# A change to a kernel

A Trainium2 kernel in Tile. Each change is traced through the code before it is run; then its result is given, and at the end why.

## The inputs

From the reference program:

~~~python
D_MODEL = 1024
BATCH = 1
SEQ = 512
DEPTH = 1
CTX_LEN = 256
GRID_W = 64
S5_WIDTH = 512
S5_GROUP = 16
S5_GROUPS = S5_WIDTH // S5_GROUP
S5_STATE = 64
S5_STEP_MIN = 1e-3
S5_STEP_MAX = 1e-1
N_DIR = 2
CONV_WIDTH = 512
CONV_K = 31
N_BRANCHES = 2
OFF_CONV = S5_WIDTH
OFF_GATE = S5_WIDTH + 2 * CONV_WIDTH
IN_COLS = OFF_GATE + N_BRANCHES * D_MODEL
N_GROUPS = 4
EXPERTS_PER_GROUP = 8
N_EXPERTS = N_GROUPS * EXPERTS_PER_GROUP
TOP_K = 2
D_EXPERT = D_MODEL // 4
N_MOD = 6
NORM_EPS = 1e-6
kernel_name = 'hybrid_s5_conformer_hmoe_dit'
~~~

## The kernel

This version passes the check below. Parts that the changes do not touch are left out, as marked.

~~~python
import math
from contextlib import ExitStack
import concourse.bass as bass
import concourse.tile as tile
from concourse import mybir
from concourse._compat import with_exitstack
from concourse.masks import make_identity
F32 = mybir.dt.float32
F32R = mybir.dt.float32r
BF16 = mybir.dt.bfloat16
I32 = mybir.dt.int32
AF = mybir.ActivationFunctionType
# ... lines 13 to 29 left out
):
    nc = tc.nc
    V, S, G, T, SY = nc.vector, nc.scalar, nc.gpsimd, nc.tensor, nc.sync
    D = 1024
    L, LC = 512, 256
    NL = L + LC
    KD = D // 128
    NG, PS5, CH = 32, 64, 16
    TC = 8
    NCH = 128
    GB = 4
# ... lines 41 to 45 left out
        if dbg is not None and name in dbg:
            SY.dma_start(out=dbg[name], in_=ap)
    const = ctx.enter_context(tc.tile_pool(name="const", bufs=1))
    dram = ctx.enter_context(tc.tile_pool(name="dram", bufs=1, space=DRAM))
    wp = ctx.enter_context(tc.tile_pool(name="wp", bufs=3))
    modp = ctx.enter_context(tc.tile_pool(name="modp", bufs=1))
# ... lines 52 to 61 left out
    def ps_mm(name, p=128):
        return ps.tile([p, 512], F32, tag="mm", name=name, bufs=4)
    def ps_s5(name, p=128):
        return ps.tile([p, 512], F32, tag="s5", name=name, bufs=2)
    def ps_tp(name, p=128):
        return ps.tile([p, 512], F32, tag="tp", name=name, bufs=2)
    def wpair(q, shape, name):
        if q % 4 == 3:
            return [wp.tile([128] + shape, F32R, tag="wx", name=name + t, bufs=2) for t in ("_h", "_l")]
        return [wp.tile([128] + shape, F32R, tag=t, name=name + t, bufs=3) for t in ("wh", "wl")]
    def wraw(name):
        return wp.tile([128, 2048], F32, tag="wr", name=name, bufs=2)
# ... lines 74 to 76 left out
        V.tensor_tensor(o, a, b, op=op)
# ... lines 78 to 81 left out
    ident = const.tile([128, 128], F32, name="ident")
# ... lines 83 to 93 left out
    SY.dma_start(out=cr[0:8], in_=c[0].rearrange("(k p) -> k p", p=128))
    SY.dma_start(out=cr[8:16], in_=c_ctx.rearrange("(k p) -> k p", p=128))
# ... lines 96 to 100 left out
    s5m = s5stack.enter_context(tc.tile_pool(name="s5m", bufs=1, side="right"))
    par = s5stack.enter_context(tc.tile_pool(name="par", bufs=2, side="right"))
# ... lines 103 to 105 left out
        S.dma_start(out=stp[64 * d:64 * d + 64, :], in_=s5_log_step[0, d:d + 1, :].to_broadcast([64, 32]))
    for i, src in enumerate((s5_lam_re, s5_lam_im)):
        S.dma_start(out=lam_n[:, i, :].rearrange("g (d p) -> g d p", d=2), in_=src[0].rearrange("d g p -> g d p"))
    for nm, src, n in (("b_ada", b_ada[0][0:2048], 16), ("g_mix", g_mix[0], 8), ("conv_b", conv_b[0], 4),
                       ("ln_g", conv_ln_g[0], 4), ("ln_b", conv_ln_b[0], 4)):
# ... lines 111 to 127 left out
        SY.dma_start(out=xt[:, 2 * h:2 * h + 2], in_=x[0, 256 * h:256 * h + 256].rearrange("(i p) d -> p i d", p=128))
    wur = []
    def load_wu(i):
        raw = modp.tile([128, KD, 256], F32, tag=("ch", "cl")[i], name="wur")
        SY.dma_start(out=raw, in_=w_in[0][:, 256 * i:256 * i + 256].rearrange("(k p) n -> p k n", p=128))
# ... lines 133 to 139 left out
        SY.dma_start(out=ctok[i], in_=ctx_in[0, 128 * i:128 * i + 128])
    load_wu(1)
    braws, craws = [], []
    for i, (bs, cs_) in enumerate(((s5_b_re, s5_c_re), (s5_b_im, s5_c_im))):
        braw = s5m.tile([64, 1024], F32, tag=("ys", "braw")[i], name="braw", bufs=1)
        SY.dma_start(out=braw, in_=bs[0].rearrange("d g p c -> (d g) (p c)"))
# ... lines 146 to 155 left out
        SY.dma_start(out=dcol[32 * g:32 * g + CH], in_=s5_d[0].rearrange("(b g c) -> g c b", c=CH, g=GB)[g])
# ... lines 157 to 179 left out
        V.tensor_reduce(out=sel32.unsqueeze(2), in_=ident.rearrange("p (c s) -> p s c", c=4), axis=mybir.AxisListType.X, op=ALU.add)
# ... lines 181 to 196 left out
            junk = wp.tile([128, 1024], F32, tag="wh", name="junk", bufs=3)
# ... lines 198 to 215 left out
    def ada_mod(j, n, mrow, ps_=ps_s5):
# ... lines 217 to 221 left out
        if j > 7:
            hs = slice(j - 8, j - 8 + n)
# ... lines 224 to 255 left out
        S.activation(rho8, h1, AF.Exp, scale=8.0)
        V.tensor_tensor(th, lam[:, 1, :], stp, op=ALU.mult)
        V.tensor_scalar(kk, th, 1.0 / TWO_PI, MAGIC, op0=ALU.mult, op1=ALU.add)
        V.tensor_scalar(kk, kk, MAGIC, None, op0=ALU.subtract)
# ... lines 260 to 263 left out
        S.activation(h1, th, AF.Sin, scale=0.5)
        V.tensor_scalar(fr, th, 8.0 / TWO_PI, None, op0=ALU.mult)
        V.tensor_scalar(kk, fr, MAGIC, MAGIC, op0=ALU.add, op1=ALU.subtract)
        V.tensor_tensor(fr, fr, kk, op=ALU.subtract)
        V.tensor_copy(frh, fr)
        V.tensor_tensor(frl, fr, frh.bitcast(F32), op=ALU.subtract)
        V.tensor_tensor(h1, h1, h1, op=ALU.mult)
# ... lines 271 to 281 left out
    def s5_turn():
        for h in range(2):
            hs = slice(16 * h, 16 * h + 16)
# ... lines 285 to 307 left out
        V.tensor_tensor(den, den, t1, op=ALU.add)
# ... lines 309 to 330 left out
        T.matmul(acc, lhsT=wh, rhs=ah, start=start, stop=False)
        T.matmul(acc, lhsT=wh, rhs=al, start=False, stop=False)
        T.matmul(acc, lhsT=wl, rhs=ah, start=False, stop=stop)
    def split(hi, lo, raw):
        S.activation(hi, raw, AF.Copy)
        V.tensor_tensor(lo, raw, hi.bitcast(F32), op=ALU.subtract)
    def wunit(raw, name, q=0):
        hi, lo = wpair(q, list(raw.shape[1:]), name)
# ... lines 339 to 342 left out
        SY.dma_start(out=raw, in_=w[:, c0:c0 + n].rearrange("(k p) n -> p k n", p=128))
# ... lines 344 to 361 left out
    with tc.manual_schedule(engines={mybir.EngineType.PE, mybir.EngineType.Activation, mybir.EngineType.DVE, mybir.EngineType.Pool}):
# ... lines 363 to 382 left out
    ch_ = modp.tile([128, KD, LC], F32R, tag="ch", name="ch_h")
    cl_ = modp.tile([128, KD, LC], F32R, tag="cl", name="ch_l")
    par_r, vbs = {}, {}
    def s5_vb(b):
        gs = slice(GB * b, GB * b + GB)
# ... lines 388 to 397 left out
    def s5_pa(b):
        gs = slice(GB * b, GB * b + GB)
# ... lines 400 to 405 left out
        V.tensor_scalar(tb2, sin, MAGIC, MAGIC, op0=ALU.add, op1=ALU.subtract)
        V.tensor_tensor(sin, sin, tb2, op=ALU.subtract)
        r["cos"], r["sin"] = cos, sin
        cl = [par.tile([128, GB, 9, CH], F32, tag=f"cl{i}", name=f"cl{i}") for i in range(2)]
# ... lines 410 to 422 left out
    def s5_bd(b):
        gs = slice(GB * b, GB * b + GB)
# ... lines 425 to 428 left out
        S.activation(cos, sin, AF.Sin, scale=math.pi)
        S.activation(sin, sin, AF.Sin, scale=2 * PI_IN)
        S.activation(cos, cos, AF.Square)
        c1, c2, cb = -2.0, 1.0, ones[:, 0:1]
        V.tensor_scalar(cos, cos, c1, c2, op0=ALU.mult, op1=ALU.add)
# ... lines 434 to 444 left out
    def s5_pk(b):
        r = par_r[b]
        cl = r["cl"]
# ... lines 448 to 453 left out
        ks = par.tile([128, 16, CH], F32, tag="ks", name="ks", bufs=1)
# ... lines 455 to 459 left out
        SY.dma_start(out=kd[b], in_=ks[:, 0:15])
        m = par.tile([128, GB, 128], F32, tag="m", name="m")
        for g in range(GB):
            src = bass.AP(kd.tensor, kd.offset + (128 * b + 32 * g) * 15 * CH, [[15 * CH, CH], [CH, TC], [1, TC * CH]])
# ... lines 464 to 472 left out
        S.activation(hf, pl_, AF.Identity, scale=gsc[:, k, 0:1], bias=mod[:, k, 0:1])
# ... lines 474 to 483 left out
    def ux_part(k, j):
        wh, wl = (a[:, k, :] for a in wu[j])
        mm3(pu[j], wh, wl, hh[:, k, :], hl[:, k, :], k == 0, k == KD - 1)
    def uc_part(k, j):
        wh, wl = (a[:, k, :] for a in wu[j])
        pcx = puc[j // 2][:, j % 2, :]
        T.matmul(pcx, lhsT=wh, rhs=ch_[:, k, :], start=(k == 0 and j % 2 == 0), stop=False, skip_group_check=True)
        T.matmul(pcx, lhsT=wh, rhs=cl_[:, k, :], start=False, stop=False, skip_group_check=True)
        T.matmul(pcx, lhsT=wl, rhs=ch_[:, k, :], start=False, stop=(k == KD - 1), skip_group_check=True)
# ... lines 493 to 496 left out
        S.dma_start(out=ybuf.rearrange("(p a) d -> p a d", p=64)[:, 4 * j:4 * j + 4], in_=zero.unsqueeze(1).to_broadcast([64, 4, D]))
    MANM = {mybir.EngineType.PE, mybir.EngineType.Activation}
    with tc.manual_schedule(engines=MANM):
# ... lines 500 to 539 left out
        SY.dma_start(out=ud[j], in_=ub)
# ... lines 541 to 546 left out
    def s5_in(b):
# ... lines 548 to 550 left out
        for i in range(2):
            for g in range(GB):
                for d in range(2):
                    T.matmul(pv[i][64 * d:64 * d + 64, g, :], lhsT=r["vt"][i][:, g, 64 * d:64 * d + 64], rhs=ut[:, g, ::1 - 2 * d], start=True, stop=True, skip_group_check=True)
# ... lines 555 to 561 left out
        ett('V')(a3, a3, a4, ALU.subtract)
# ... lines 563 to 567 left out
        for i, src in enumerate((a1, a3)):
            V.tensor_tensor_scan(so[i], rhf, src, 0.0, op0=ALU.mult, op1=ALU.add)
        st = [s5m.tile([128, GB, 64], F32, tag="sst", name=f"st{i}", bufs=4) for i in range(2)]
# ... lines 571 to 573 left out
        V.tensor_tensor(b1, sv[0], co, op=ALU.mult)
        V.tensor_tensor(b2, sv[1], si, op=ALU.mult)
        V.tensor_tensor(b3_, sv[0], si, op=ALU.mult)
        V.tensor_tensor(b4, sv[1], co, op=ALU.mult)
        for d in range(2):
            h = slice(64 * d, 64 * d + 64)
            ett('V')(st[0][h, :, ::1 - 2 * d], b1[h], b2[h], ALU.subtract)
            ett('G')(st[1][h, :, ::1 - 2 * d], b3_[h], b4[h], ALU.add)
        return ut, st
    def s5_read(b, ut, st):
        r = par_r.pop(b)
        pyt = ps_mm("py").rearrange("p (g n) -> p g n", g=GB)
        py = [pyt[64 * (g % 2):64 * (g % 2) + 64, g // 2, :] for g in range(GB)]
        for g2 in range(0, GB, 2):
            for i in range(2):
                for g in (g2, g2 + 1):
                    T.matmul(py[g], lhsT=st[i][:, g, :], rhs=r["cl"][i][:, g, 0:8, :].rearrange("p q h -> p (q h)"),
                             start=(i == 0), stop=False, skip_group_check=True)
            for g in (g2, g2 + 1):
                T.matmul(py[g], lhsT=ut[:, g, 32:96], rhs=r["m"][:, g, :], start=False, stop=True, skip_group_check=True)
        if b % 2 == 0:
            ysb.append(s5m.tile([64, TC, 128], F32, tag="ys", name="ys", bufs=1))
# ... lines 596 to 600 left out
    def s5_out(j):
        pt = ps_tp("pt")
        for t in range(TC):
            T.transpose(pt[:, 64 * t:64 * t + 64], ysb[j][:, t, :], ident[0:64, 0:64])
        y = sm.tile([128, L], F32, tag="yt", name="yt", bufs=1)
        S.activation(y.rearrange("p (c t) -> p c t", t=TC), pt.rearrange("p (t c) -> p c t", t=TC), AF.Copy)
        S.activation(yh[:, j, :], y, AF.Copy)
        V.tensor_tensor(yl[:, j, :], y, yh.bitcast(F32)[:, j, :], op=ALU.subtract)
    vp = [modp.tile([128, 2, ROWS, PADW], F32, tag=t, name=f"vp{t}") for t in ("ch", "cl")]
# ... lines 610 to 622 left out
    def z_split(t):
        if t < len(zt):
            c0, i, _ = zt[t]
            raw = zraw[c0][:, :, 128 * i:128 * i + 128]
            zu[t] = wpair(0, list(raw.shape[1:]), "zu")
            S.activation(zu[t][0], raw, AF.Copy)
            (G if t in ZPOOL else V).tensor_tensor(zu[t][1], raw, zu[t][0].bitcast(F32), op=ALU.subtract)
    def z_tile(t):
# ... lines 631 to 634 left out
        acc = ps_mm("zp")
        for k in range(KD):
            mm3(acc, w[0][:, k, :], w[1][:, k, :], hh[:, k, :], hl[:, k, :], k == 0, k == KD - 1)
        if kind == "a":
            zp.append(acc)
            return
        sg = t2k("sg")
        S.activation(sg, acc, AF.Sigmoid)
        if kind == "b":
            jb = t // 4
            V.scalar_tensor_tensor(vp[jb][:, i, :, HALF:HALF + RW], sg.rearrange("p (r t) -> p r t", r=ROWS), 0.0,
                                   zp.pop().rearrange("p (r t) -> p r t", r=ROWS), op0=ALU.add, op1=ALU.mult)
            conv_taps(2 * jb + i)
        else:
            SY.dma_start(out=gd[2 * kind + i], in_=sg)
# ... lines 650 to 654 left out
    def conv_taps(j):
        src = vp[j // 2][:, j % 2]
        dst = cacc[j // 2][:, j % 2, :].rearrange("p (r t) -> p r t", r=ROWS)
        e = V
        taps.append(lambda: e.tensor_scalar(dst, src[:, :, 0:RW], cwt[:, j, 0:1], col("conv_b", j), op0=ALU.mult, op1=ALU.add))
        for k in range(1, TAPS):
            taps.append(lambda k=k: e.scalar_tensor_tensor(dst, src[:, :, k:k + RW], cwt[:, j, k:k + 1], dst, op0=ALU.mult, op1=ALU.add))
# ... lines 662 to 666 left out
    def ada_load(m):
        if m < 32:
            n, q = divmod(m, 4)
            araw[m] = wp.tile([128, 2, 512], F32, tag="wx", name="wa3", bufs=2)
            SY.dma_start(out=araw[m], in_=w_ada[0][256 * q:256 * q + 256, 2048 + 512 * n:2560 + 512 * n].rearrange("(k p) n -> p k n", p=128))
    def ada_step(m):
# ... lines 673 to 677 left out
        if n in ADA_PE:
            pm = ps_tp("pma")
# ... lines 680 to 689 left out
        for i in range(2):
            k = 2 * q + i
            S.activation(raw[:, i], raw[:, i], AF.Copy, scale=condz[:, k, 8:9])
# ... lines 693 to 695 left out
    def ada_sum(n):
# ... lines 697 to 701 left out
        SY.dma_start(out=bg, in_=rows2(b_ada[0, 2048 + 512 * n:2560 + 512 * n]))
        pr = ps_tp("padr")
        T.matmul(pr[0:np_, 0:w], lhsT=lh, rhs=a[:, 0:w], start=True, stop=True)
        V.tensor_tensor(bg, pr[0:np_, 0:w], bg, op=ALU.add)
        if n in (4, 5):
            gf = t2k("adg", p=np_)[:, 0:w]
            SY.dma_start(out=gf, in_=rows2(g_ffn[0, 512 * (n - 4):512 * (n - 4) + 512]))
            V.scalar_tensor_tensor(bg, bg, 1.0, gf, op0=ALU.add, op1=ALU.mult)
        SY.dma_start(out=rows2(adr[n]), in_=bg)
    def gate_load(ct):
        t = t2k("gl")
        SY.dma_start(out=t, in_=gd[ct])
        return t
    at = [0]
    def ada(n):
        for _ in range(n):
            if at[0] % 4 == 2 and 2 < at[0] <= 32 + 2:
                ada_sum((at[0] - 2) // 4 - 1)
            if at[0] < 32:
                ada_step(at[0])
            at[0] += 1
# ... lines 723 to 729 left out
    with tc.manual_schedule(engines=MANM):
# ... lines 731 to 739 left out
        MID = {"R": lambda b: s5_read(b, *inp.pop(b)), "U": lambda b: s5_ut(b + 2), "P": lambda b: if_(s5_pa, b + 2), "a": lambda b: ada(1),
               "A": lambda b: zt_(3 * b + 3), "B": lambda b: zt_(3 * b + 4), "C": lambda b: zt_(3 * b + 5),
               "O": lambda b: s5_out(b // 2) if b % 2 else None, "D": lambda b: if_(s5_bd, b + 2), "b": lambda b: if_(s5_pv, b + 2),
# ... lines 743 to 760 left out
    e1 = ctx.enter_context(tc.tile_pool(name="e1", bufs=3, reuse_waits="tile"))
    NE, NGR = 32, 4
    NLG = 8 + NE
    NT = L // 128
    U32 = mybir.dt.uint32
    mz = ctx.enter_context(tc.tile_pool(name="mz", bufs=1, reuse_waits="tile"))
    wr_t = mz.tile([128, KD, NLG], F32, name="wr_t")
    G.memset(wr_t, 0.0)
    SY.dma_start(out=wr_t[:, :, 0:4], in_=w_route_group[0].rearrange("(k p) n -> p k n", p=128))
    SY.dma_start(out=wr_t[:, :, 8:NLG], in_=w_route_expert[0].rearrange("(k p) n -> p k n", p=128))
    br_t = mz.tile([128, NLG], F32, name="br_t")
    G.memset(br_t, -3.0e38)
    SY.dma_start(out=br_t[:, 0:4], in_=b_route_group[0:1, :].to_broadcast([128, 4]))
    SY.dma_start(out=br_t[:, 8:NLG], in_=b_route_expert[0:1, :].to_broadcast([128, 32]))
# ... lines 775 to 786 left out
    h2d = dram.tile([L, D], F32, name="h2d")
    x1d = dram.tile([L, D], F32, name="x1d")
# ... lines 789 to 793 left out
    ex = mz.tile([128, NT, 2], F32, name="ex")
    rk = mz.tile([128, NT, 2], F32, name="rk")
    ab = mz.tile([128, NT, 3, NE], BF16, name="ab")
    oh = mz.tile([128, NT, 2, 128], BF16, name="oh")
    rv = mz.tile([128, NT, 2, 2, NE], BF16, name="rv")
    e3 = ctx.enter_context(tc.tile_pool(name="e3", bufs=4, reuse_waits="tile"))
# ... lines 800 to 807 stand in the diff
        if j < 7:
# ... lines 809 to 834 stand in the diff
    post = poststack.enter_context(tc.tile_pool(name="post", bufs=1, side="right", reuse_waits="tile"))
    pmu = ps_tp("pmu")
    for j in range(4):
        T.matmul(pmu, lhsT=ones, rhs=cacc[j // 2][:, j % 2], start=(j == 0), stop=(j == 3))
    mu = t2k("mu")
    S.activation(mu, pmu, AF.Copy, scale=1.0 / 512.0)
    pvr = ps_tp("pvr")
    for j in range(4):
        cj = cacc[j // 2][:, j % 2]
        V.tensor_tensor(cj, cj, mu, op=ALU.subtract)
        sq = t2k("sq")
        S.activation(sq, cj, AF.Square)
        T.matmul(pvr, lhsT=ones, rhs=sq, start=(j == 0), stop=(j == 3))
    rs = t2k("rs")
    S.activation(rs, pvr, AF.Sqrt, bias=eps, scale=1.0 / 512.0)
    V.reciprocal(rs, rs)
    for j in range(4):
        cj = cacc[j // 2][:, j % 2]
        V.tensor_tensor(cj, cj, rs, op=ALU.mult)
        S.activation(cj, cj, AF.Silu, scale=col("ln_g", j), bias=col("ln_b", j))
    mh = post.tile([128, 8, L], F32R, tag="mh", name="mh")
    ml = post.tile([128, 8, L], F32R, tag="ml", name="ml")
    for jb in range(2):
        raw = wraw("wglu").rearrange("p (a k n) -> p a k n", a=2, k=4)
        for a in range(2):
            SY.dma_start(out=raw[:, a], in_=w_glu[0][:, 512 * a + 256 * jb:512 * a + 256 * jb + 256].rearrange("(k p) n -> p k n", p=128))
        u = [wunit(raw[:, a], f"glu{a}") for a in range(2)]
        for i in range(2):
            ada(1)
            pq = []
            for a in range(2):
                p_ = ps_mm("pglu")
                for k in range(4):
                    mm3(p_, u[a][0][:, k, 128 * i:128 * i + 128], u[a][1][:, k, 128 * i:128 * i + 128], yh[:, k, :], yl[:, k, :], k == 0, k == 3)
                pq.append(p_)
            sg = t2k("sgl")
            one, hf_ = 1.0, 0.5
            S.activation(sg, pq[1], AF.Tanh, scale=0.5)
            V.scalar_tensor_tensor(sg, sg, one, pq[0], op0=ALU.add, op1=ALU.mult)
            S.activation(gl_[0][:, 2 * jb + i, :], sg, AF.Copy, scale=hf_)
            V.scalar_tensor_tensor(gl_[1][:, 2 * jb + i, :], sg, hf_, gl_[0].bitcast(F32)[:, 2 * jb + i, :], op0=ALU.mult, op1=ALU.subtract)
    cy = xp.tile([128, 2, 4, L], F32R, tag="x16", name="cy")
    for j in range(4):
        cj = cacc[j // 2][:, j % 2]
        S.activation(cy[:, 0, j, :], cj, AF.Copy)
        V.tensor_tensor(cy[:, 1, j, :], cj, cy.bitcast(F32)[:, 0, j, :], op=ALU.subtract)
    acc = [modp.tile([128, 2048], F32, tag=t, name=f"acc_{t}") for t in ("ch", "cl")]
    def mod_load(h, r):
        SY.dma_start(out=acc[h][:, 1024 * r:1024 * r + 1024], in_=adr[4 * h + 2 * r:4 * h + 2 * r + 2].rearrange("(o n) d -> o (n d)", o=1).to_broadcast([128, 1024]))
# ... lines 884 to 886 left out
    for jb in range(2):
        ua, ub_ = [], []
        raws = [wload(nm, w[0], 512 * jb, k=4, n=512) for nm, w in (("wao", w_a_out), ("wbo", w_b_out))]
        for q in range(2):
            for raw, lst in zip(raws, (ua, ub_)):
                lst.append(wunit(raw[:, :, 256 * q:256 * q + 256], f"wab{q}"))
        for i in range(4):
# ... lines 894 to 896 left out
            for u, ah, al in ((ua, gl_[0], gl_[1]), (ub_, cy[:, 0], cy[:, 1])):
                p_ = ps_mm("pab")
                w_h, w_l = u[i // 2]
                c0 = 128 * (i % 2)
                for k in range(4):
                    mm3(p_, w_h[:, k, c0:c0 + 128], w_l[:, k, c0:c0 + 128], ah[:, k, :], al[:, k, :], k == 0, k == 3)
                pq.append(p_)
# ... lines 904 to 908 left out
            S.activation(mh[:, ct, :], m1, AF.Copy, scale=hf_)
            V.scalar_tensor_tensor(ml[:, ct, :], m1, hf_, mh.bitcast(F32)[:, ct, :], op0=ALU.mult, op1=ALU.subtract)
    ada(35 - at[0])
    for h, r in ((0, 1), (1, 0)):
        mod_load(h, r)
    def logits(plog, src, hf):
        ph = ps_tp("ph")
        for k in range(4):
            T.transpose(ph[:, 128 * k:128 * k + 128], src[:, 128 * k:128 * k + 128], ident)
        ht = t2k("ht")
        S.activation(ht, ph, AF.Copy)
        for k in range(4):
            T.matmul(plog[:, 0:NLG], lhsT=ht[:, 128 * k:128 * k + 128], rhs=wr_t[:, 4 * hf + k, :], start=(hf == 0 and k == 0), stop=(hf == 1 and k == 3))
    def route_const():
        plog = ps_s5("plog")
# ... lines 924 to 927 left out
    def route_half(i, hf):
        if hf == 0:
            xgt[i] = t4k("xgt")
            plogs[i] = ps_s5("plog")
        cs_ = slice(512 * hf, 512 * hf + 512)
        (V if hf else G).tensor_tensor(xgt[i][:, cs_], xr[:, i, cs_], g2[:, cs_], op=ALU.mult)
        logits(plogs[i], xgt[i][:, cs_], hf)
    def route(i):
        rsi = rs2[:, i:i + 1]
        V.tensor_tensor(rsi, ss2[:, i, 0:1], ss2[:, i, 1:2], op=ALU.add)
        S.activation(rsi, rsi, AF.Sqrt, bias=eps, scale=1.0 / D)
        V.reciprocal(rsi, rsi)
        h2 = xgt[i]
        V.scalar_tensor_tensor(h2, h2, rsi, sh2, op0=ALU.mult, op1=ALU.add)
# ... lines 942 to 946 left out
        V.max(out=mxs[:, i, 0], in_=lg[:, 0:8])
        V.max_index(out=mi[:, 0:8], in_max=mxs[:, i, 0], in_values=lg[:, 0:8])
# ... lines 949 to 953 left out
        V.max(out=mxs[:, i, 1], in_=mlg)
        V.max_index(out=mi[:, 8:16], in_max=mxs[:, i, 1], in_values=mlg)
        V.tensor_copy(ex[:, i, :], mi[:, 8:10])
        a2 = ab[:, i, 0:2, :]
        V.tensor_tensor(a2, io128[:, 0:NE].unsqueeze(1).to_broadcast([128, 2, NE]), ex[:, i, :].unsqueeze(2).to_broadcast([128, 2, NE]), op=ALU.is_equal)
        V.tensor_tensor(ab[:, i, 2, :], ab[:, i, 0, :], ab[:, i, 1, :], op=ALU.add)
        prk = ps_tp("prk")
        for j in range(i + 1):
            T.matmul(prk[:, 0:NE], lhsT=(onesb if j < i else tri), rhs=ab[:, j, 2, :], start=(j == 0), stop=(j == i))
        for a in range(2):
            V.tensor_tensor(rv[:, i, :, a, :], a2, pos[:, i, :, a].unsqueeze(2).to_broadcast([128, 2, NE]), op=ALU.mult)
        rt = sc_[:, 40:104].rearrange("p (q e) -> p q e", q=2)
        V.tensor_tensor(rt, a2, prk[:, 0:NE].unsqueeze(1).to_broadcast([128, 2, NE]), op=ALU.mult)
        V.tensor_reduce(out=rk[:, i, :].unsqueeze(2), in_=rt, axis=mybir.AxisListType.X, op=ALU.add)
        V.tensor_tensor(oh[:, i], io128.unsqueeze(1).to_broadcast([128, 2, 128]), rk[:, i, :].unsqueeze(2).to_broadcast([128, 2, 128]), op=ALU.is_equal)
    xr = xp.tile([128, 4, D], F32, tag="x16", name="xr")
    SY.dma_start(out=xr, in_=x[0].rearrange("(i p) d -> p i d", p=128))
    for hf in range(2):
        if hf == 1:
            for m in range(5, 7):
                load_p(m)
        uo = []
        for q in range(2):
            raw = wraw("wo").rearrange("p (k n) -> p k n", k=4)
            SY.dma_start(out=raw, in_=w_o[0][512 * q:512 * q + 512, 512 * hf:512 * hf + 512].rearrange("(k p) n -> p k n", p=128))
            for r_ in range(2):
                uo.append(wunit(raw[:, 2 * r_:2 * r_ + 2, :], f"wo{r_}", 2 * q + r_))
        def wo_mm(po, i, k):
            w_h, w_l = uo[k // 2]
            ts_ = slice(128 * i, 128 * i + 128)
            T.matmul(po, lhsT=mh[:, k, ts_], rhs=w_h[:, k % 2, :], start=(k == 0), stop=False)
            T.matmul(po, lhsT=ml[:, k, ts_], rhs=w_h[:, k % 2, :], start=False, stop=False)
            T.matmul(po, lhsT=mh[:, k, ts_], rhs=w_l[:, k % 2, :], start=False, stop=(k == KD - 1))
# ... lines 987 to 992 left out
        if hf == 0:
            pos_ = [ps_mm("po") for i in range(4)]
            for k in range(KD):
# ... lines 996 to 1000 left out
        else:
            for i in range(4):
                route_half(i, 0)
                po = ps_mm("po")
                for k in range(KD):
                    wo_mm(po, i, k)
                wo_out(po, i)
                G.dma_start(out=x1d[128 * i:128 * i + 128], in_=xr[:, i, :])
                route_half(i, 1)
                if i > 0:
                    route(i - 1)
            route(3)
    poststack.close()
# ... lines 1014 to 1020 stand in the diff
    SY.dma_start(out=gt2, in_=adr[6:8].rearrange("(o n) d -> o (n d)", o=1).to_broadcast([128, D]))
    xgs = [mo.tile([128, D], F32, name=f"xg{j}", tag=f"xg{j}", bufs=1) for j in range(NXG)]
    for a_ in xgs:
        G.memset(a_, 0.0)
    pw = mz2.tile([128, NT, 2], F32, name="pw")
    def weights():
        d = mz2.tile([128, NT, 8], F32, name="wd")
        V.tensor_tensor(d[:, :, 0:4], lgs[:, :, 0:4], mxs[:, :, 0, 0:1].to_broadcast([128, NT, 4]), op=ALU.subtract)
        V.tensor_tensor(d[:, :, 4:5], mxs[:, :, 1, 1:2], mxs[:, :, 1, 0:1], op=ALU.subtract)
        S.activation(d[:, :, 0:5], d[:, :, 0:5], AF.Exp)
        V.tensor_reduce(out=d[:, :, 5:6], in_=d[:, :, 0:4], axis=mybir.AxisListType.X, op=ALU.add)
# ... lines 1032 to 1035 left out
    def indices(pt, p, n, name):
        em = mz2.tile([128, 2, n], F32, tag="ixe", name=name + "_e", bufs=1)[0:p]
        t = mz2.tile([128, 2, n], F32, tag="ixs", name=name + "_s", bufs=1)[0:p]
        V.tensor_copy(t, pt)
# ... lines 1040 to 1047 left out
    pt = ps_tp("ptab")
    n = 0
    for i in range(NT):
        for q in range(2):
            T.matmul(pt[:, 0:2 * NE], lhsT=oh[:, i, q, :], rhs=rv[:, i, q].rearrange("p a e -> p (a e)"), start=(n == 0), stop=(n == 2 * NT - 1))
            n += 1
    ix = indices(pt[:, 0:2 * NE].rearrange("p (a e) -> p a e", a=2), 128, NE, "tb")
    pcnt = ps_s5("pcnt")
    for i in range(NT):
        T.matmul(pcnt[0:1, 0:NE], lhsT=onesb[:, 0:1], rhs=ab[:, i, 2, :], start=(i == 0), stop=(i == NT - 1))
    cnt = mz2.tile([1, 5, NE], F32, name="cnt")
    V.tensor_copy(cnt[:, 0], pcnt[0:1, 0:NE])
    SIZES = (16, 32, 48, 64, 96, 128)
    size = mz2.tile([1, NE], I32, name="size")
    V.tensor_scalar(cnt[:, 1], cnt[:, 0], float(SIZES[0]), None, op0=ALU.is_gt)
    for n_ in SIZES[1:-1]:
        V.scalar_tensor_tensor(cnt[:, 1] if n_ < SIZES[-2] else size, cnt[:, 0], float(n_), cnt[:, 1], op0=ALU.is_gt, op1=ALU.add)
    V.tensor_scalar(cnt[:, 2], cnt[:, 0], 128.0, None, op0=ALU.is_gt)
    for b in range(2, NT):
        V.scalar_tensor_tensor(cnt[:, 2], cnt[:, 0], 128.0 * b, cnt[:, 2], op0=ALU.is_gt, op1=ALU.add)
    V.tensor_tensor_scan(cnt[:, 3], onesf1, cnt[:, 2], 0.0, op0=ALU.mult, op1=ALU.add)
# ... lines 1069 to 1101 stand in the diff
    def scatter(idx, y):
        return G.indirect_dma_start(out=ybuf, out_offset=bass.IndirectOffsetOnAxis(ap=idx, axis=0), in_=y, in_offset=None,
                             bounds_check=2 * L - 1, oob_is_err=False)
# ... lines 1105 to 1148 stand in the diff
    more = {}
    def by_size(e, f, lo=0, hi=len(SIZES)):
        if hi - lo == 1:
            return [f(SIZES[lo])]
        mid = (lo + hi) // 2
        with tc.If(more[e] > mid - 1) as big:
            r = by_size(e, f, mid, hi)
        with big.Else():
            r += by_size(e, f, lo, mid)
        return r
    def gather_e(e):
        if e < NE:
            more[e] = nc.values_load(size[0:1, e:e + 1], engines=[EN.Pool], min_val=0, max_val=len(SIZES) - 1, skip_runtime_bounds_check_because=BYC)
            by_size(e, lambda n: gather(xgs[e % NXG][0:n], ix[0:n, 0, e:e + 1]))
    scattered = []
    def scatter_e(e, y):
        ins = by_size(e, lambda n: scatter(ix[0:n, 1, e:e + 1], y[0:n]))
        for i_ in ins:
            for p_ in scattered:
                tc.declare_no_dep(i_.ins if hasattr(i_, "ins") else i_, p_.ins if hasattr(p_, "ins") else p_, reason="rows of different experts")
        scattered.extend(ins)
# ... lines 1170 to 1173 left out
    n_gen = nc.values_load(ngen[0:1, 0:1], min_val=0, max_val=4, skip_runtime_bounds_check_because=BYC)
    with tc.If(n_gen > 0):
        with tc.For_i(0, n_gen, 1):
            row = mz2.tile([1, 3, NE], F32, name="grow")
# ... lines 1178 to 1180 left out
            V.tensor_tensor(row[:, 1], row[:, 0], io128[0:1, 0:NE], op=ALU.mult)
# ... lines 1182 to 1187 left out
            pbb = ps_tp("pbb")
# ... lines 1189 to 1191 left out
            pt = ps_tp("ptg")
            n = 0
            for i in range(NT):
                for q in range(2):
                    g8 = mz2.tile([128, 8], F32, tag="g8", name="g8", bufs=2)
                    V.tensor_scalar(g8[:, 0:1], ex[:, i, q:q + 1], eb[:, 0:1], None, op0=ALU.is_equal)
                    V.tensor_tensor(g8[:, 1:2], rk[:, i, q:q + 1], eb[:, 1:2], op=ALU.subtract)
                    og = mz2.tile([128, 128], BF16, tag="og", name="og", bufs=2)
                    V.tensor_scalar(og, io128, g8[:, 1:2], None, op0=ALU.is_equal)
                    rg = mz2.tile([128, 2], BF16, tag="rg", name="rg", bufs=2)
                    V.tensor_scalar(rg, pos[:, i, q, :], g8[:, 0:1], None, op0=ALU.mult)
                    T.matmul(pt[:, 0:2], lhsT=og, rhs=rg, start=(n == 0), stop=(n == 2 * NT - 1))
                    n += 1
            ixg = indices(pt[:, 0:2].unsqueeze(2), 128, 1, "tg")
# ... lines 1206 to 1212 stand in the diff
                        SY.dma_start(out=v[:, :, a, :], in_=ws[a][256 * q:256 * q + 256].rearrange("(k p) n -> p k n", p=128))
                else:
                    SY.dma_start(out=t, in_=ws[2][128 * (q - 4):128 * (q - 4) + 128])
                return t
# ... lines 1217 to 1223 stand in the diff
                    T.transpose(pt[:, 128 * k:128 * k + 128], xg[:, 512 * h + 128 * k:512 * h + 128 * k + 128], ident)
                S.activation(xt_[:, 512 * h:512 * h + 512], pt, AF.Copy)
            pgg = ps_mm("peg")
            for q in range(4):
# ... lines 1228 to 1244 stand in the diff
        for h in range(2):
            t = eraw("x1").rearrange("p (i d) -> p i d", i=2)
            SY.dma_start(out=t, in_=x1d[256 * h:256 * h + 256].rearrange("(i p) d -> p i d", p=128))
            x1s.append(t)
        x1s.append(eraw("gfin")[:, 0:1024])
        SY.dma_start(out=x1s[2], in_=g_final.rearrange("(o d) -> o d", o=1).to_broadcast([128, D]))
    DIRECT = (NE - 2, NE - 1)
    last = {}
    sel = mz2.tile([128, 2, 2, NT, 2], F32, name="sel")
    def last_weights():
        for j, e in enumerate(DIRECT):
            V.tensor_scalar(sel[:, j, 0], ex, float(e), None, op0=ALU.is_equal)
            V.tensor_tensor(sel[:, j, 1], sel[:, j, 0], pw, op=ALU.mult)
            V.tensor_tensor(sel[:, j, 1, :, 0], sel[:, j, 1, :, 0], sel[:, j, 1, :, 1], op=ALU.add)
    def last_prepare(j):
        g, t = (xgs[j][:, 512 * k:512 * k + 512].rearrange("p (i s) -> p i s", i=NT) for k in range(2))
        gtt(g, oh[:, :, 0, :], sel[:, j, 0, :, 0:1].to_broadcast([128, NT, 128]), ALU.mult)
        gtt(t, oh[:, :, 1, :], sel[:, j, 0, :, 1:2].to_broadcast([128, NT, 128]), ALU.mult)
# ... lines 1263 to 1269 stand in the diff
            T.transpose(pt[:, 128 * i:128 * i + 128], xgs[j][:, 128 * i:128 * i + 128], ident)
        S.activation(last["oh"][:, 512 * j:512 * j + 512], pt, AF.Copy)
        pg = ps_tp("pgs")
        for i in range(NT):
# ... lines 1274 to 1284 stand in the diff
            V.tensor_tensor(parts[1][:, hs], y[:, hs], parts[0].bitcast(F32)[:, hs], op=ALU.subtract)
        last[j] = parts
    ssf = mz2.tile([128, 2, NT], F32, name="ssf")
    yrs, xis = [], []
    def last_rows():
        for i in range(NT):
            t = eraw("yr").rearrange("p (q d) -> p q d", q=2)
            yb = bass.AP(ybuf.tensor, ybuf.offset + 128 * i * D, [[D, 128], [L * D, 2], [1, D]])
            ld = SY.dma_start(out=t, in_=yb)
            for p_ in scattered:
                tc.add_manual_dep(ld.ins if hasattr(ld, "ins") else ld, (p_.ins if hasattr(p_, "ins") else p_).name, mybir.DependencyInfo(mybir.DependencyClass.Sync, mybir.DependencyReason.DATA), reason="results of every expert")
            yrs.append(t)
            xis.append(x1s[i // 2][:, i % 2])
    def last_add0(i):
        S.activation(yrs[i][:, 0], yrs[i][:, 0], AF.Copy, scale=pw[:, i, 0:1])
    def last_add1(i):
        y = yrs[i][:, 0]
        V.scalar_tensor_tensor(y, yrs[i][:, 1], pw[:, i, 1:2], y, op0=ALU.mult, op1=ALU.add)
        if i < 2:
            gtt(y, y, gt2, ALU.mult)
            gtt(xis[i], xis[i], y, ALU.add)
        else:
            V.tensor_tensor(y, y, gt2, op=ALU.mult)
            V.tensor_tensor(xis[i], xis[i], y, op=ALU.add)
    def last_out(i):
        for h in range(2):
            hs = slice(512 * h, 512 * h + 512)
            pf = ps_mm("pf")
            for j in range(2):
                for r_ in range(2):
                    T.matmul(pf, lhsT=last["oh"][:, 512 * j + 128 * i:512 * j + 128 * i + 128], rhs=last[j][r_][:, hs], start=(j + r_ == 0), stop=(j + r_ == 2))
            V.tensor_tensor(xis[i][:, hs], xis[i][:, hs], pf, op=ALU.add)
        S.activation(yrs[i][:, 0], xis[i], AF.Square, accum_out=ssf[:, 0, i:i + 1])
        S.activation(ssf[:, 1, i:i + 1], ssf[:, 0, i:i + 1], AF.Sqrt, bias=eps, scale=1.0 / D)
    def last_norm(i):
        xi = xis[i]
        V.reciprocal(ssf[:, 1, i:i + 1], ssf[:, 1, i:i + 1])
        if i < 2:
            S.activation(xi, xi, AF.Copy, scale=ssf[:, 1, i:i + 1])
            gtt(xi, xi, x1s[2], ALU.mult)
        else:
# ... lines 1326 to 1347 stand in the diff
                last_loads()
# ... lines 1349 to 1380 stand in the diff
                last_y(pd, 0)
            if e == NE:
                S.activation(rs2, rs2, AF.Sqrt)
                for i in range(4):
                    last_add0(i)
# ... lines 1386 to 1401 stand in the diff
                last_rows()
        for i in range(NT):
            if i > 1:
                last_add1(i)
            last_out(i)
            if i > 0:
                last_norm(i - 1)
        last_norm(NT - 1)
_INS = ['x', 'c', 'ctx', 'c_ctx', 'w_ada', 'b_ada', 'g_mix', 'g_ffn', 'w_in',
# ... lines 1411 to 1413 left out
        'w_exp_gate', 'w_exp_up', 'w_exp_down', 'g_final']
_OUTS = [((1, 512, 1024), 'float32')]
def kernel(**inputs):
# ... lines 1417 to 1423 left out
    for name in _INS:
        a = _np.ascontiguousarray(inputs[name])
        arrays[f"in_{name}_dram"] = a
        args.append(nc.dram_tensor(f"in_{name}_dram", a.shape, _mybir.dt.from_np(a.dtype), kind="ExternalInput").ap())
    for i, (shape, dtype) in enumerate(_OUTS):
        dt = _mybir.dt.from_np(_np.dtype(dtype))
        args.append(nc.dram_tensor(f"out_{i}_dram", shape, dt, kind="ExternalOutput").ap())
# ... lines 1431 to 1435 left out
~~~

## The check

Each version is built for the chip and then run in the instruction-level simulator with its race detector on. The run must end, and the outputs must be finite and agree with the reference within bounds. A version can fail by a data race, a semaphore race, a deadlock, NaN or inf, wrong values, a read of memory that it has not written, or a refusal by the build. The simulator fills memory that was never written with NaN and refuses most reads of bytes that still belong to an earlier tile. Tile gives a tile its slot at its first write; tiles of one tag take their slots in the order in which the code first writes them, while other ready work may be reordered; a deadlock over slots is found when the kernel is built. The race detector takes semaphore waits and drains, with what follows from them, as order. Queue order serves between TensorE's matmuls and transposes, except in the row-tile case below; on another engine it does not order a compute instruction's write after an earlier compute instruction's read, whatever the distance. It also counts as data races, when nothing orders them, two engines on one PSUM bank and 32-partition quadrant, reads included; two matmuls from different row tiles of one tiling mode into one bank and quadrant; and two Pool instructions in which different Q7 cores both read or both write the same 16 partitions, the cores being counted from each operand's start partition. A wait on an engine's compute instruction covers its earlier compute instructions. Most reads of SBUF or PSUM bytes last written under another tensor's name are refused, padding included.

## Change 1, to the kernel above

~~~diff
--- before.py
+++ after.py
@@ -800,8 +800,12 @@
     gl_ = [e3.tile([128, 4, L], F32R, tag="er", name=f"gl{i}") for i in range(2)]
     erc = [0]
     er2 = {}
+    NER = 20
+    PIECES = range(9, 13)
     def eraw(name):
-        j = erc[0] % 13
+        while erc[0] % NER in PIECES:
+            erc[0] += 1
+        j = erc[0] % NER
         erc[0] += 1
         if j < 3:
             return e1.tile([128, 2048], F32, tag="er", name=name)
@@ -809,26 +813,31 @@
             return e3.tile([128, 2048], F32, tag="er", name=name)
         if j < 9:
             return wraw(name)
-        if j < 11:
-            return modp.tile([128, 2048], F32, tag=("ch", "cl")[j - 9], name=name)
-        if j == 11:
+        if j < 15:
+            return modp.tile([128, 2048], F32, tag=("ch", "cl")[j - 13], name=name)
+        if j == 15:
             er2[0] = xp.tile([128, 4096], F32, tag="x16", name=name)
-        return er2[0][:, 2048 * (j - 11):2048 * (j - 11) + 2048]
-    def part_load(gate, up, down, h, q=SY):
+        if j < 17:
+            return er2[0][:, 2048 * (j - 15):2048 * (j - 15) + 2048]
+        return mo_[0].tile([128, 2048], F32, tag="er", name=name, bufs=3)
+    mo_ = []
+    def part_load(src, q=SY):
+        src = src.rearrange("(p k) n -> p (k n)", p=128)
+        j = erc[0] % NER
+        if j in PIECES:
+            erc[0] += 1
+            t = [wp.tile([128, 1024], F32, tag=g, name="eraw", bufs=3 if j < 12 else 2) for g in (("wh", "wl") if j < 12 else ("wx", "wx"))]
+            for i in range(2):
+                q.dma_start(out=t[i], in_=src[:, 1024 * i:1024 * i + 1024])
+            return t
         t = eraw("eraw")
-        if h < 2:
-            t = t.rearrange("p (a k n) -> p a k n", a=2, k=4)
-            for a, src in enumerate((gate, up)):
-                q.dma_start(out=t[:, a], in_=src[512 * h:512 * h + 512].rearrange("(p k) n -> p k n", k=4))
-        else:
-            t = t.rearrange("p (k n) -> p k n", k=2)
-            q.dma_start(out=t, in_=down.rearrange("(p k) n -> p k n", k=2))
-        return t
+        q.dma_start(out=t, in_=src)
+        return [t[:, 0:1024], t[:, 1024:2048]]
     eraws = {}
     def load_p(m, *a):
         if m < 3 * 32:
             e = m // 3
-            eraws.setdefault(e, []).append(part_load(w_exp_gate[0, e], w_exp_up[0, e], w_exp_down[0, e], m % 3, *a))
+            eraws.setdefault(e, []).append(part_load((w_exp_gate, w_exp_up, w_exp_down)[m % 3][0, e], *a))
     for m in range(5):
         load_p(m)
     poststack = ExitStack()
@@ -1014,7 +1023,8 @@
     smstack.close()
     mo = ctx.enter_context(tc.tile_pool(name="mo", bufs=2, side="right", reuse_waits="tile"))
     mz2 = ctx.enter_context(tc.tile_pool(name="mz2", bufs=1, side="right", reuse_waits="tile"))
-    for m in range(7, 9):
+    mo_.append(mo)
+    for m in range(7, 13):
         load_p(m)
     NXG = 2
     gt2 = mo.tile([128, D], F32, name="gt2", tag="gt2", bufs=1)
@@ -1069,33 +1079,6 @@
     ngen = mz2.tile([1, 1], I32, name="ngen")
     V.tensor_copy(ngen, cnt[:, 3, NE - 1:NE])
     V.tensor_tensor(cnt[:, 4], cnt[:, 3], cnt[:, 2], op=ALU.subtract)
-    def gu_views(r, q, u):
-        src = r[q // 2][:, :, 2 * (q % 2):2 * (q % 2) + 2, :].rearrange("p a k n -> p k a n")
-        return [t.rearrange("p k (a n) -> p k a n", a=2) for t in u] + [src]
-    def unit_hi(r, q):
-        u = wpair(q, [2, 512], "ew")
-        hi, lo, src = gu_views(r, q, u)
-        S.activation(hi, src, AF.Copy)
-        return u
-    def unit_lo(r, q, u, keep=False):
-        hi, lo, src = gu_views(r, q, u)
-        i = V.tensor_tensor(lo, src, hi.bitcast(F32), op=ALU.subtract)
-        if keep:
-            tc.keep_in_program_order(i)
-        return u
-    def unit_gu(r, q):
-        return unit_lo(r, q, unit_hi(r, q))
-    def unit_d_hi(r, q):
-        u = [mo.tile([128, 1024], F32R, tag=t, name="e" + t, bufs=2) for t in ("dh", "dl")]
-        S.activation(u[0], r[2][:, q, :], AF.Copy)
-        return u
-    def unit_d_lo(r, q, u, keep=False):
-        i = V.tensor_tensor(u[1], r[2][:, q, :], u[0].bitcast(F32), op=ALU.subtract)
-        if keep:
-            tc.keep_in_program_order(i)
-        return u
-    def unit_d(r, q):
-        return unit_d_lo(r, q, unit_d_hi(r, q))
     def gather(xg, idx):
         G.indirect_dma_start(out=xg, out_offset=None, in_=h2d, in_offset=bass.IndirectOffsetOnAxis(ap=idx, axis=0),
                              bounds_check=L - 1, oob_is_err=False)
@@ -1105,44 +1088,43 @@
     def tile_x(xg, st, h):
         pt = ps_tp("pxt").rearrange("p (k s) -> p k s", k=4)
         for k in range(4):
-            T.transpose(pt[:, k, :], xg[:, 512 * h + k:512 * h + 512:4], ident)
-        sh_ = st[:, 4 * h:4 * h + 4]
-        S.activation(sh_[:, :, 0, :], pt, AF.Copy)
-        V.tensor_tensor(sh_[:, :, 1, :], pt, sh_.bitcast(F32)[:, :, 0, :], op=ALU.subtract)
+            T.transpose(pt[:, k, :], xg[:, 4 * h + k:D:8], ident)
+        if h:
+            V.tensor_copy(st[:, 4:8], pt)
+        else:
+            S.activation(st[:, 0:4], pt, AF.Copy)
     def new_st():
-        return mo.tile([128, KD, 2, 128], F32R, tag="st", name="st")
-    def tile_gu(pg, st, unit, q):
-        w_h, w_l = unit
-        for k2 in range(2):
-            k = 2 * q + k2
-            T.matmul(pg, lhsT=st[:, k, 0, :], rhs=w_h[:, k2, :], start=(k == 0), stop=False)
-            T.matmul(pg, lhsT=st[:, k, 1, :], rhs=w_h[:, k2, :], start=False, stop=False)
-            T.matmul(pg, lhsT=st[:, k, 0, :], rhs=w_l[:, k2, :], start=False, stop=(k == KD - 1))
+        return mo.tile([128, KD, 128], F32, tag="st", name="st")
+    HP = (slice(0, 64), slice(64, 128))
+    def tile_gu(pg, st, r, a, ks):
+        for k in ks:
+            cs_ = slice(256 * (k % 4), 256 * (k % 4) + 256)
+            for w in range(2):
+                T.matmul(pg[a][HP[a if w else 1 - a], 0:256], lhsT=st[:, k, HP[a]], rhs=r[w][k // 4][:, cs_], start=(k == 0), stop=(k == KD - 1), skip_group_check=True)
     def tile_act(pg):
-        sg = mo.tile([128, 256], F32, tag="sge", name="sge", bufs=1)
-        S.activation(sg, pg[:, 0:256], AF.Silu)
-        V.tensor_tensor(sg, pg[:, 256:512], sg, op=ALU.mult)
+        sg = mo.tile([128, 256], F32, tag="sge", name="sge", bufs=2)
+        for a in range(2):
+            S.activation(sg[HP[a]], pg[a][HP[1 - a], 0:256], AF.Silu)
+            V.tensor_tensor(sg[HP[a]], pg[a][HP[a], 0:256], sg[HP[a]], op=ALU.mult)
         return sg
     def tile_at(sg):
-        pa = ps_s5("pat")[:, 0:256].rearrange("p (k s) -> p k s", k=2)
+        pa = ps_tp("pat")[:, 0:256].rearrange("p (k s) -> p k s", k=2)
         for k in range(2):
             T.transpose(pa[:, k, :], sg[:, k:256:2], ident)
-        at = mo.tile([128, 2, 2, 128], F32R, tag="at", name="at", bufs=1)
-        S.activation(at[:, :, 0, :], pa, AF.Copy)
-        V.tensor_tensor(at[:, :, 1, :], pa, at.bitcast(F32)[:, :, 0, :], op=ALU.subtract)
+        at = mo.tile([128, 2, 128], F32, tag="at", name="at", bufs=1)
+        S.activation(at, pa, AF.Copy)
         return at
-    def tile_down(pd, at, unit, k):
-        w_h, w_l = unit
-        hs = [slice(512 * h, 512 * h + 512) for h in range(2)]
-        for h in range(2):
-            T.matmul(pd[h], lhsT=at[:, k, 0, :], rhs=w_h[:, hs[h]], start=(k == 0), stop=False)
-            T.matmul(pd[h], lhsT=at[:, k, 0, :], rhs=w_l[:, hs[h]], start=False, stop=False)
-        for h in range(2):
-            T.matmul(pd[h], lhsT=at[:, k, 1, :], rhs=w_h[:, hs[h]], start=False, stop=(k == 1))
+    def tile_down(pd, at, r, a):
+        for k in range(2):
+            for h in range(2):
+                T.matmul(pd[a][HP[1 - a if h else a]], lhsT=at[:, k, HP[a]], rhs=r[2][k][:, 512 * h:512 * h + 512], start=(k == 0), stop=(k == 1), skip_group_check=True)
+    def new_y():
+        return mo.tile([128, D], F32, tag="ye", name="ye", bufs=3)
     def tile_y(pd):
-        y = mo.tile([128, D], F32, tag="ye", name="ye", bufs=3)
-        for h in range(2):
-            S.activation(y[:, 512 * h:512 * h + 512], pd[h], AF.Copy)
+        y = new_y()
+        for a in range(2):
+            V.tensor_copy(y[HP[a], 0:512], pd[a][HP[a]])
+            S.activation(y[HP[a], 512:1024], pd[a][HP[1 - a]], AF.Copy)
         return y
     EN = mybir.EngineType
     BYC = "a count of tokens"
@@ -1206,7 +1188,7 @@
             er = nc.values_load(eid[0:1, 0:1], engines=[EN.SP], min_val=0, max_val=NE - 1, skip_runtime_bounds_check_because=BYC)
             ws = [w[0, bass.ds(er, 1)].rearrange("e d n -> (e d) n") for w in (w_exp_gate, w_exp_up, w_exp_down)]
             def w_part(q):
-                t = mo.tile([128, 1024], F32R, tag=("dh", "dl")[q % 2], name="gw", bufs=2).bitcast(F32)
+                t = wp.tile([128, 1024], F32, tag=("wh", "wl")[q % 2], name="gw", bufs=3)
                 if q < 4:
                     v = t.rearrange("p (k a n) -> p k a n", k=2, a=2)
                     for a in range(2):
@@ -1217,7 +1199,7 @@
             xg = mo.tile([128, D], F32, tag="ye", name="xgg", bufs=3)
             G.memset(xg, 0.0)
             gather(xg, ixg[:, 0])
-            xt_ = new_st().bitcast(F32).rearrange("p k a s -> p (k a s)")
+            xt_ = new_st().rearrange("p k s -> p (k s)")
             for h in range(2):
                 pt = ps_tp("pxt")
                 for k in range(4):
@@ -1228,17 +1210,23 @@
                 t = w_part(q)
                 for k in range(2 * q, 2 * q + 2):
                     T.matmul(pgg, lhsT=xt_[:, 128 * k:128 * k + 128], rhs=t[:, 512 * (k % 2):512 * (k % 2) + 512], start=(k == 0), stop=(k == KD - 1))
-            sg = tile_act(pgg)
+            sg = mo.tile([128, 256], F32, tag="sge", name="sge", bufs=2)
+            S.activation(sg, pgg[:, 0:256], AF.Silu)
+            V.tensor_tensor(sg, pgg[:, 256:512], sg, op=ALU.mult)
             pa = ps_s5("pat")
             for k in range(2):
                 T.transpose(pa[:, 128 * k:128 * k + 128], sg[:, 128 * k:128 * k + 128], ident)
-            S.activation(xt_[:, 1024:1280], pa[:, 0:256], AF.Copy)
+            at_ = mo.tile([128, 256], F32, tag="at", name="atg", bufs=1)
+            S.activation(at_, pa[:, 0:256], AF.Copy)
             pd = [ps_mm("ped0"), ps_mm("ped1")]
             for k in range(2):
                 t = w_part(4 + k)
                 for h in range(2):
-                    T.matmul(pd[h], lhsT=xt_[:, 1024 + 128 * k:1152 + 128 * k], rhs=t[:, 512 * h:512 * h + 512], start=(k == 0), stop=(k == 1))
-            scattered.append(scatter(ixg[:, 1], tile_y(pd)))
+                    T.matmul(pd[h], lhsT=at_[:, 128 * k:128 * k + 128], rhs=t[:, 512 * h:512 * h + 512], start=(k == 0), stop=(k == 1))
+            yg = new_y()
+            for h in range(2):
+                S.activation(yg[:, 512 * h:512 * h + 512], pd[h], AF.Copy)
+            scattered.append(scatter(ixg[:, 1], yg))
             V.tensor_scalar(itr[:, 0:1], itr[:, 0:1], 1.0, None, op0=ALU.add)
     x1s = []
     def last_loads():
@@ -1263,7 +1251,7 @@
         gtt(g, g, t, ALU.add)
     def last_turn(j):
         if j == 0:
-            last["oh"] = new_st().rearrange("p k a s -> p (k a s)")
+            last["oh"] = mo.tile([128, 1024], F32R, tag="st", name="loh")
             last["gs"] = mz2.tile([128, 2], F32, name="gs")
         pt = ps_tp("pht")
         for i in range(NT):
@@ -1274,11 +1262,14 @@
             T.matmul(pg[:, 0:1], lhsT=xgs[j][:, 128 * i:128 * i + 128], rhs=sel[:, j, 1, i, 0:1], start=(i == 0), stop=(i == NT - 1))
         V.tensor_copy(last["gs"][:, j:j + 1], pg[:, 0:1])
     def last_y(pd, j):
-        y = mo.tile([128, D], F32, tag="ye", name="ye", bufs=3)
+        y = new_y()
         parts = wpair(0, [D], "yp")
+        for a in range(2):
+            S.activation(y[HP[a], 512:1024], pd[a][HP[1 - a]], AF.Copy)
         for h in range(2):
             hs = slice(512 * h, 512 * h + 512)
-            V.scalar_tensor_tensor(y[:, hs], pd[h], last["gs"][:, j:j + 1], gt2[:, hs], op0=ALU.mult, op1=ALU.mult)
+            for a in range(2):
+                V.scalar_tensor_tensor(y[HP[a], hs], y[HP[a], hs] if h else pd[a][HP[a]], last["gs"][HP[a], j:j + 1], gt2[HP[a], hs], op0=ALU.mult, op1=ALU.mult)
             S.activation(parts[0][:, hs], y[:, hs], AF.Copy)
         for h in range(2):
             hs = slice(512 * h, 512 * h + 512)
@@ -1326,22 +1317,27 @@
             V.scalar_tensor_tensor(xi, xi, ssf[:, 1, i:i + 1], x1s[2], op0=ALU.mult, op1=ALU.mult)
         SY.dma_start(out=out[0, 128 * i:128 * i + 128], in_=xi)
     MAN = {EN.PE, EN.Activation, EN.DVE}
-    ug, ud_, st, pgs = {}, {}, {}, {}
+    st, pgs, wide = {}, {}, {}
+    def load_wide(e):
+        if e < NE - 2:
+            wide[e] = nc.values_load(size[0:1, e:e + 1], engines=[EN.PE], min_val=0, max_val=len(SIZES) - 1, skip_runtime_bounds_check_because=BYC)
+    def second(e, f):
+        if e < NE - 2:
+            with tc.If(wide[e] > SIZES.index(64)):
+                f()
+        else:
+            f()
     with tc.manual_schedule(engines=MAN):
+        load_wide(0)
         st[0] = new_st()
-        ug[0] = [unit_gu(eraws[0], q) for q in range(1)]
-        early = [unit_hi(eraws[0], q) for q in range(1, 4)]
-        ud_[0] = [unit_d_hi(eraws[0], q) for q in range(2)]
-        for q, u in enumerate(early, 1):
-            ug[0].append(unit_lo(eraws[0], q, u))
-        for q in range(2):
-            unit_d_lo(eraws[0], q, ud_[0][q])
         for h in range(2):
             tile_x(xgs[0], st[0], h)
-        for m in range(9, 13):
+        for m in range(13, 17):
             load_p(m, S)
+        for m in range(17, 20):
+            load_p(m)
         for e in range(NE + 1):
-            for m in range(3 * e + 13, 3 * e + 16):
+            for m in range(3 * e + 20, 3 * e + 23):
                 load_p(m)
             gather_e(e + NXG)
             if e == NE - 3:
@@ -1349,32 +1345,25 @@
             if e > 0:
                 sg = tile_act(pgs.pop(e - 1))
             if e < NE:
-                if e > 0:
-                    ug[e].append(unit_gu(eraws[e], 3))
-                pgs[e] = ps_mm("peg")
-                for q in range(2):
-                    tile_gu(pgs[e], st[e], ug[e][q], q)
-            if e + 1 < NE:
-                u0 = unit_hi(eraws[e + 1], 0)
-                st[e + 1] = new_st()
+                pgs[e] = (ps_mm("peg"), ps_s5("pegb"))
+                tile_gu(pgs[e], st[e], eraws[e], 0, range(4))
+            load_wide(e + 1)
             if e > 0:
                 at = tile_at(sg)
+            if e < NE:
+                tile_gu(pgs[e], st[e], eraws[e], 0, range(4, 8))
             if e + 1 < NE:
-                ug[e + 1] = [unit_lo(eraws[e + 1], 0, u0)]
+                st[e + 1] = new_st()
                 for h in range(2):
                     tile_x(xgs[(e + 1) % NXG], st[e + 1], h)
-                ug[e + 1].append(unit_gu(eraws[e + 1], 1))
+            if e < NE:
+                second(e, lambda: tile_gu(pgs[e], st[e], eraws[e], 1, range(8)))
             if e > 0:
-                pd = [ps_mm("ped0"), ps_mm("ped1")]
-                tile_down(pd, at, ud_[e - 1][0], 0)
-            if 0 < e < NE:
-                ud_[e] = [unit_d(eraws[e], 0)]
-            if e > 0:
-                tile_down(pd, at, ud_[e - 1][1], 1)
-            if 0 < e < NE:
-                ud_[e].append(unit_d(eraws[e], 1))
+                pd = (ps_mm("ped"), ps_s5("pedb"))
+                tile_down(pd, at, eraws[e - 1], 0)
+                second(e - 1, lambda: tile_down(pd, at, eraws[e - 1], 1))
             if 0 < e < NE - 1:
-                y = tile_y(pd)
+                scatter_e(e - 1, tile_y(pd))
             if e == NE - 1:
                 for j in range(2):
                     last_turn(j)
@@ -1386,16 +1375,9 @@
                 last_add1(0)
                 last_add1(1)
                 last_y(pd, 1)
-            if e < NE:
-                for q in range(2, 4):
-                    tile_gu(pgs[e], st[e], ug[e][q], q)
-            if e + 1 < NE:
-                ug[e + 1].append(unit_gu(eraws[e + 1], 2))
             if e == 1:
                 weights()
                 last_weights()
-            if 0 < e < NE - 1:
-                scatter_e(e - 1, y)
             if e >= NE - 3 and e < NE - 1:
                 last_prepare(e - NE + 3)
             if e == NE - 2:
~~~

### Trace

1. The hunks, in order.
 - `eraw`/`part_load`: the ring grows from 13 to 20 positions. Positions 9 to 12 become pairs of `wp` tiles tagged `wh`/`wl` or `wx`; 13, 14 are `ch`/`cl`, 15, 16 are `x16`, and 17 to 19 are `mo` tag `er`, bufs 3.
 - `load_p`: one tensor per m, in order gate, up, down.
 - After `smstack.close()`: loads m = 7 to 12.
 - The high/low split units and tags `dh`, `dl` go.
 - `tile_x`, `tile_gu`, `tile_act`, `tile_at`, `tile_down`, `tile_y`: single fp32, 64-column halves, two PSUM tiles (`mm` and `s5`).
 - `w_part` in the general loop: from `mo` `dh`/`dl` to `wp` `wh`/`wl`, bufs 3. That loop also gets its own `sge`, `at` and `ye` tiles.
 - `last_turn`, `last_y`: new shapes and half-partition reads.
 - Main loop: `load_wide`, `second` (a runtime `tc.If` on PE), new load distances and order.

2. Space in `mo`, per partition. Added: `er` 3 x 8192 = 24576 and one more `sge` of 1024. Removed: `dh`/`dl` 4 x 4096 = 16384, `st` 2 x (8192 - 4096) = 8192, `at` 2048 - 1024 = 1024. The sum is 25600 - 25600 = 0 bytes. The `wp` pieces are [128, 1024] F32, 4096 bytes, like the existing tiles of those tags. Space does not grow here.

3. Do the half matmuls in `tile_gu` collide? For a = 0, gate goes to `pg[0][64:128]` and up to `pg[0][0:64]`; for a = 1 the halves swap in `pg[1]`. Contraction is always 128 partitions, so no second row tile arises. The Trainium skill's PSUM page puts the zero region at bank times written quadrants, so the `start` of one half leaves the other half's bits alone. In `tile_down`, h = 0 lands in `HP[a]` and h = 1 in the other half, so the same reasoning holds.

4. Layout of contraction rows. `"(p k) n -> p (k n)"` over 1024 rows gives row 8p + k at column block k. `tile_x` takes `xg[:, 4 * h + k:D:8]`, which is feature 8p + 4h + k. `r[w][k // 4]` with `256 * (k % 4)` picks the same k. For down, 256 rows give 2p + k, and `sg[:, k:256:2]` matches. The arithmetic agrees.

5. Ring positions by hand. m = 0 to 4 take 0 to 4. m = 5, 6 take `e3`. m = 7, 8 take `wr`. m = 9, 10, 11 each meet `j in PIECES` with j < 12 and create one `wh` and one `wl` tile, bufs 3. m = 12 creates two `wx` tiles, bufs 2. All six loads are coded at `for m in range(7, 13): load_p(m)`, right after `smstack.close()`. So after m = 11 all three `wh` slots and all three `wl` slots belong to m = 9, 10, 11.

6. Who releases those slots? m = 9, 10, 11 are gate, up, down of expert 3 (`e = m // 3`). Their readers are `tile_gu(pgs[e], st[e], eraws[e], ...)` at trip e = 3, and `tile_down(pd, at, eraws[e - 1], ...)` at trip e = 4. Both lie in the last `manual_schedule` block.

7. Who asks for `wh` or `wl` in between? The general loop stands between: `with tc.If(n_gen > 0): with tc.For_i(0, n_gen, 1):`. Its `w_part(q)` now does `wp.tile([128, 1024], F32, tag=("wh", "wl")[q % 2], name="gw", bufs=3)`. For q = 0 the first write is the `SY.dma_start` into `v`. It needs a fourth `wh` slot while m = 9, 10, 11 hold the three. The earliest release is of m = 9, after expert 3's gate matmuls.

8. Can expert 3's matmuls be scheduled before the general loop? An `If` block is scheduled as a discrete unit whose inside cannot mix with the outside, so the whole loop would have to follow trip 3. The loop's `xt_ = new_st()` is a tile of tag `st` coded before `st[0]`, and tiles of one tag are first written in code order. So `st[0]` to `st[3]` cannot be written before the loop's `xt_` is. Expert 3's matmul reads `st[3]`. The cycle is: `gw` waits for release of m = 9, that waits for `st[3]`, that waits for `xt_` inside the loop, and the loop as a unit needs `gw`.

9. Does a run with n_gen = 0 escape? The slot allocation is made when the kernel is built, whatever the runtime count. `gw` is allocated in the traced body regardless. Before the change `gw` lived in `dh`/`dl`, whose other users (`unit_d_hi`) were all coded after the loop, so no cycle existed.

10. Does the steady state add another cycle? m = 3e + 20 reuses expert e's positions, released in trips e and e + 1, with loads twenty ahead. In `last_y`, `wpair(0, [D], "yp")` at e = 31 needs a slot of m = 89, 90 or 91, expert 29's down and expert 30's gate and up, all read at e = 30. Those releases come earlier, so this part does not block.

11. Conditional halves. For e < NE - 2, `second(e, ...)` writes `pg[1]` only when the size index exceeds `SIZES.index(64)`, that is above 64 tokens. Yet `tile_act` runs `for a in range(2)` and reads `pg[1]` always; `tile_y` reads `pd[1]` always. With 512 x 2 assignments over 32 experts the mean is 32, so some expert always skips the branch. Then `pegb` bytes last belong to an earlier `s5` tile such as `pcnt` or `plog`. No printed line writes them otherwise. That is a second fault, a stale read, met only in a run.

12. Ranking. The slot cycle of steps 5 to 8 holds on every schedule and is met while building; the stale read of step 11 needs the simulator to reach the expert loop. The forecast is a slot deadlock at build over `wh`/`wl`, between the preloaded expert 3 pieces and the general loop's `gw`.

Verdict before the run: it deadlocks (chance of passing: 4 in 100).

### Result

The version deadlocked.

~~~text
DeadlockException: Deadlock detected!
Tile eraw_4715 (needed by I-4716, InstDMACopy from kernel.py::834) is waiting for a slot of tag 'er' of pool 'e1' (bufs=3); all of that tag's slots are held by eraw_3266, eraw_3268, eraw_3270.
Tile eraw_4798 (needed by I-4799, InstDMACopy from kernel.py::834) is waiting for a slot of tag 'er' of pool 'e3' (bufs=4); all of that tag's slots are held by eraw_3272, eraw_3274, eraw_4023, eraw_4025.
Tile eraw_4946 (needed by I-4947, InstDMACopy from kernel.py::834) is waiting for a slot of tag 'wr' of pool 'wp' (bufs=2); all of that tag's slots are held by eraw_4385, eraw_4387.
Tile eraw_5214 (needed by I-5216, InstDMACopy from kernel.py::831) is waiting for a slot of tag 'wx' of pool 'wp' (bufs=2); all of that tag's slots are held by eraw_4401, eraw_4402.
Tile gw_4637 (needed by I-4512, BassTileConditionalBlock from kernel.py::1157) is waiting for a slot of tag 'wh' of pool 'wp' (bufs=3); all of that tag's slots are held by eraw_4389, eraw_4393, eraw_4397.
Tile eraw_5351 (needed by I-5352, InstDMACopy from kernel.py::834) is waiting for a slot of tag 'er' of pool 'mo' (bufs=3); all of that tag's slots are held by eraw_4709, eraw_4711, eraw_4713.
If the tiles on a line above must be live at the same time, raise bufs= for their tag or give some of them another tag.
  line 1413, in kernel: with _tile.TileContext(nc) as tc:
~~~

## Trying a fix

Steps 5 to 8 found it: gw_4637 lacks a wh slot while eraw_4389, eraw_4393 and eraw_4397 wait behind the loop. The idle `er` slots of `mo` can serve gw, keeping the preloads. Step 11's skipped halves need defined zeros, so `second` must write them first.

~~~diff
--- before.py
+++ after.py
@@ -1189,5 +1189,5 @@
             ws = [w[0, bass.ds(er, 1)].rearrange("e d n -> (e d) n") for w in (w_exp_gate, w_exp_up, w_exp_down)]
             def w_part(q):
-                t = wp.tile([128, 1024], F32, tag=("wh", "wl")[q % 2], name="gw", bufs=3)
+                t = mo.tile([128, 2048], F32, tag="er", name="gw", bufs=3)[:, 0:1024]
                 if q < 4:
                     v = t.rearrange("p (k a n) -> p k a n", k=2, a=2)
@@ -1322,6 +1322,7 @@
         if e < NE - 2:
             wide[e] = nc.values_load(size[0:1, e:e + 1], engines=[EN.PE], min_val=0, max_val=len(SIZES) - 1, skip_runtime_bounds_check_because=BYC)
-    def second(e, f):
+    def second(e, half, f):
         if e < NE - 2:
+            V.memset(half, 0.0)
             with tc.If(wide[e] > SIZES.index(64)):
                 f()
@@ -1358,9 +1359,9 @@
                     tile_x(xgs[(e + 1) % NXG], st[e + 1], h)
             if e < NE:
-                second(e, lambda: tile_gu(pgs[e], st[e], eraws[e], 1, range(8)))
+                second(e, pgs[e][1][:, 0:256], lambda: tile_gu(pgs[e], st[e], eraws[e], 1, range(8)))
             if e > 0:
                 pd = (ps_mm("ped"), ps_s5("pedb"))
                 tile_down(pd, at, eraws[e - 1], 0)
-                second(e - 1, lambda: tile_down(pd, at, eraws[e - 1], 1))
+                second(e - 1, pd[1], lambda: tile_down(pd, at, eraws[e - 1], 1))
             if 0 < e < NE - 1:
                 scatter_e(e - 1, tile_y(pd))
~~~

The loop now borrows three slots whose next users, m = 17 to 19, are coded after it, so the cycle opens without added space. The two memsets cover every column that `tile_act` and `tile_y` read, and a taken branch overwrites them with `start`. The risk is the new DVE write becoming the first write of `pegb` and `pedb`, the two `s5` slots, and further faults past the build in conditional PE blocks. Chance of passing: 62 in 100.

The patched version passed the check.

The run confirms that both changes together pass; the patched version was not run on a chip. Moving `gw` cures the slot cycle and keeps the preloads, but ties m = 17 to 19 to the loop's `er` tiles. The memsets give the skipped halves defined zeros at the price of two DVE writes for each of experts 0 to 29; no run tested them alone. When the branch is skipped, `scatter_e` sends only `y[0:n]` with n at most 64, so the zeros themselves do not reach `ybuf`. What the memsets meet is the check's rule on reads. By the code, coding m = 9 to 12 after the loop would also open the cycle, giving up their prefetch ahead of the loop; no run shows it.

## Why change 1 failed

The deciding rule comes from the check's text: a tile gets its slot at its first write, and tiles of one tag are first written in code order. The cycle as traced in step 8 also uses that the `If` block is scheduled as one unit, so the loop cannot write `xt_` before `gw` has a slot. Before the change the general loop's weights used `dh`/`dl`, whose next users, the expert units, were all coded after it. For the halves, the check's text refuses bytes last written under another name; the old code wrote whole tiles without a branch.

On a chip. The build stops while the instructions are being ordered, so no program exists and nothing reaches a chip.

The trace in hindsight. Steps 5 to 8 decided it, and the message confirms the wait of `gw` and its three holders. It does not print the `st` edge, which the code gives. The run of the patched version also bears out step 10: once `gw` has other slots, the build finds no slot cycle in the expert loop.

Step 11 named a second fault that the failing version never reached. Its code reading holds, since `tile_act` and `tile_y` read the second PSUM tile even when `second` skips its matmuls, but no run had the slot repair without the memsets. The simulator's answer to that alone is not shown.

To carry over. When prefetches are moved ahead of a conditional loop and a tile in that loop is moved to a tag they fill, count the tag's slots at the loop. Then check whether the readers that free them can be ordered before it, given the code order of every other tag both use. Where a branch may skip a write, check that every later read still has defined bytes.
